# A change to a kernel

A Trainium2 kernel in raw Bass for eight cores. Each change is traced through the code before it is run; then its result is given, and at the end why.

## The inputs

From the reference program:

~~~python
D_MODEL = 1024
BATCH = 8
SEQ = 2048
DEPTH = 4
DEC_BATCH = 128
DEC_SEQ = 4
PAST_LEN = 16384
D_MIX = D_MODEL
D_POOL = D_MIX // 4
POOL_WINDOWS = (2, 4, 8, 16)
POOL_GROUPS = len(POOL_WINDOWS)
POOL_GC = D_POOL // POOL_GROUPS
POOL_PAST = max(POOL_WINDOWS) - 1
D_SCONV = (D_MIX - D_POOL) // 2
D_CCONV = D_MIX - D_POOL - D_SCONV
SCONV_K = 3
CCONV_K = 31
FFN_K = 3
D_FF = ((8 * D_MODEL // 3 + 127) // 128) * 128
D_IN = D_POOL + 3 * D_SCONV + 2 * D_CCONV
EPS = 1e-6
def setup_inputs(seed: int = 0) -> dict:
    key = jax.random.key(seed)
    ks = iter(jax.random.split(key, 32))
    def nrm(shape, s):
        return jax.random.normal(next(ks), shape, jnp.float32) * s
    return {
        "x_prompt": nrm((BATCH, SEQ, D_MODEL), 1.0),
        "x_sample": nrm((DEC_BATCH, DEC_SEQ, D_MODEL), 1.0),
        "c_prompt": nrm((BATCH, D_MODEL), 1.0),
        "c_sample": nrm((DEC_BATCH, D_MODEL), 1.0),
        "state_pool": nrm((DEPTH, DEC_BATCH, POOL_PAST, D_POOL), 1.0),
        "state_sconv": nrm((DEPTH, DEC_BATCH, SCONV_K - 1, D_SCONV), 1.0),
        "state_cconv": nrm((DEPTH, DEC_BATCH, CCONV_K - 1, D_CCONV), 0.5),
        "state_ffn": nrm((DEPTH, DEC_BATCH, FFN_K - 1, 2 * D_FF), 1.0),
        "w_ada": nrm((DEPTH, D_MODEL, 6 * D_MODEL), 0.5 * D_MODEL ** -0.5),
        "b_ada": nrm((DEPTH, 6 * D_MODEL), 0.01),
        "g_mix_pre": 1.0 + nrm((DEPTH, D_MODEL), 0.05),
        "g_mix_post": 1.0 + nrm((DEPTH, D_MODEL), 0.05),
        "g_ffn_pre": 1.0 + nrm((DEPTH, D_MODEL), 0.05),
        "g_ffn_post": 1.0 + nrm((DEPTH, D_MODEL), 0.05),
        "w_in": nrm((DEPTH, D_MODEL, D_IN), D_MODEL ** -0.5),
        "pool_w": nrm((DEPTH, POOL_GROUPS, POOL_GC, POOL_GC), POOL_GC ** -0.5),
        "pool_scale": 1.0 + nrm((DEPTH, D_POOL), 0.1),
        "sconv_w": nrm((DEPTH, SCONV_K, D_SCONV), SCONV_K ** -0.5),
        "cconv_w": nrm((DEPTH, CCONV_K, D_CCONV), CCONV_K ** -0.5),
        "cconv_b": nrm((DEPTH, D_CCONV), 0.01),
        "cln_g": 1.0 + nrm((DEPTH, D_CCONV), 0.05),
        "cln_b": nrm((DEPTH, D_CCONV), 0.01),
        "w_out": nrm((DEPTH, D_MIX, D_MODEL), D_MIX ** -0.5),
        "w_up": nrm((DEPTH, D_MODEL, 2 * D_FF), D_MODEL ** -0.5),
        "ffn_conv_w": nrm((DEPTH, FFN_K, 2 * D_FF), FFN_K ** -0.5),
        "w_down": nrm((DEPTH, D_FF, D_MODEL), D_FF ** -0.5),
    }
~~~

## The kernel

This version passes the check below. Parts that the changes do not touch are left out, as marked.

~~~python
import numpy as np
import concourse.bass as bass
import concourse.mybir as mybir
from concourse.bass_utils import run_bass_kernel_spmd
F32 = mybir.dt.float32
BF16 = mybir.dt.bfloat16
AF = mybir.ActivationFunctionType
ALU = mybir.AluOpType
NCORES = 8
D = 1024
KC = 8
DEPTH = 4
SEQ = 2048
NS = 64
DP, DS, DC, DFF = 256, 384, 384, 2816
DIN = 2176
NFC = 44
NPAIR = 22
EPS = 1e-6
NPC = 512
NPIECE = SEQ // NPC
NCOL = NPC + NS
HP, HS, HC, HF = 15, 2, 30, 2
RPW = NPC + 28
OT_P, OT_S = 0, 2 * (HP + NS)
OT_C = OT_S + 3 * (HS + 32)
OT_F = OT_C + 3 * (HC + NS)
NOT = OT_F + NFC * (HF + 32)
PO = {}
# ... lines 30 to 35 left out
NPT = _o
NWS = 5
WSLOT = 1536
NUPB, NACC, NTN, NSQ = 6, 8, 4, 3
WIN_PARTS = (("gb", 1792, 384), ("ga", 1408, 384), ("up", 0, 256), ("hb", 256, 384), ("cg", 1024, 384), ("bg", 640, 384))
def segs_of(q):
    return ("p", "s") if q == NPIECE - 1 else ("p",)
def ncols(seg):
    return NPC if seg == "p" else NS
class Done:
    def __init__(self, nc, name, known, step=1):
        self.sem, self.name, self.step, self.known = nc.alloc_semaphore(name), name, step, known
        self.value, self.made = 0, {}
    def inc(self, key):
        self.value += self.step
        self.made[key] = self.value
        return self.sem
    def at(self, key):
        if self.known is None:
            return self.made.get(key, self.step)
        return self.known[self.name][key]
class Queue:
    def __init__(self, engine):
        self.engine, self.past = engine, {}
    def wait_ge(self, done, key):
        v = done.at(key)
        if self.past.get(done.name, 0) < v:
            self.engine.wait_ge(done.sem, v)
            self.past[done.name] = v
class Banks:
    def __init__(self, banks):
        self.banks, self.groups, self.of = banks, [], {}
    def take(self, g):
        n = len(self.groups)
        self.of[g] = self.banks[n % len(self.banks)]
        self.groups.append(g)
        return self.of[g], (self.groups[n - len(self.banks)] if n >= len(self.banks) else None)
def program(nc, known):
    def din(name, shape):
        return nc.dram_tensor(name, list(shape), F32, kind="ExternalInput").ap()
    def dout(name, shape):
        return nc.dram_tensor(name, list(shape), F32, kind="ExternalOutput").ap()
# ... lines 78 to 91 left out
    gl_d = nc.dram_tensor("gated_rows", [3, 128, HC + NPC], BF16).ap()
    gls_d = nc.dram_tensor("gated_rows_s", [3, 128, 16 * (HC + 4)], BF16).ap()
# ... lines 94 to 99 left out
    arena = nc.alloc_sbuf_tensor("arena", [128, nwords], F32)
    psum = nc.alloc_psum_tensor("psum", [128, 4096], F32)
    top = [0]
    def alloc(words):
        lo = top[0]
        top[0] += words
        assert top[0] <= nwords, top[0]
        return lo
    def at(lo, words, dt=F32):
        ap = arena[:, lo:lo + words]
        return ap if dt == F32 else ap.bitcast(dt)
    def new(words, dt=F32):
        return at(alloc(words), words, dt)
    def chunks(lo, n, dt):
        full = at(lo, n * (NCOL if dt == F32 else NCOL // 2), dt).rearrange("p (c n) -> p c n", c=n)
        return {"full": full, "p": [full[:, c, 0:NPC] for c in range(n)], "s": [full[:, c, NPC:NCOL] for c in range(n)],
                "sall": full[:, :, NPC:NCOL]}
# ... lines 117 to 119 left out
    X = chunks(x_lo, KC, F32)
    H = chunks(hc_lo, KC, BF16)
    CAT = chunks(hc_lo + KC * NCOL // 2, KC, BF16)
    FF = chunks(hc_lo, KC, F32)
    MX = chunks(a_lo, KC, F32)
    AA = chunks(a_lo, NPAIR, BF16)
    WR_lo = [alloc(WSLOT) for _ in range(NWS)]
    PT = new(DEPTH * NPT).rearrange("p (l n) -> p l n", l=DEPTH)
    DVA = [new(6 * KC * 17).rearrange("p (w c s) -> p w c s", w=6, c=KC) for _ in range(DEPTH)]
# ... lines 129 to 132 left out
    PW = new(DEPTH * 2 * 64, BF16).rearrange("p (l c n) -> p l c n", l=DEPTH, c=2)
    CIN = new(KC * 17)
    CT = new(KC * 17 // 2, BF16).rearrange("p (k s) -> p k s", k=KC)
    RS = {"p": new(NPC), "s": new(NS)}
    SQ = [new(NPC // 2, BF16) for _ in range(NSQ)]
    TN = [new(NCOL) for _ in range(NTN)]
    HALO_P = [new(2 * HP).rearrange("p (c n) -> p c n", c=2) for _ in range(DEPTH)]
    HALO_S = [new(3 * HS).rearrange("p (c n) -> p c n", c=3) for _ in range(DEPTH)]
    HALO_C = [new(3 * HC // 2, BF16).rearrange("p (c n) -> p c n", c=3) for _ in range(DEPTH)]
    HALO_F = [new(NFC * HF // 2, BF16).rearrange("p (c r) -> p c r", c=NFC) for _ in range(DEPTH)]
    MODT = new(48 * 17).rearrange("p (c s) -> p c s", c=48)
    UPSP = new(2 * 16 * HP).rearrange("p (c b r) -> p c b r", c=2, r=HP)
    ZSP = new(3 * 16 * HS).rearrange("p (c b r) -> p c b r", c=3, r=HS)
    UPS = new(NFC * 16 * HF // 2, BF16).rearrange("p (c b r) -> p c b r", c=NFC, b=16)
    OT = new(NOT)
    TAIL_P = OT[:, OT_P:OT_S].rearrange("p (c n) -> p c n", c=2)
    TAIL_S = OT[:, OT_S:OT_C].rearrange("p (c n) -> p c n", c=3)
    GT = OT[:, OT_C:OT_F].rearrange("p (c n) -> p c n", c=3)
    FST = OT[:, OT_F:NOT].rearrange("p (c n) -> p c n", c=NFC)
    def padded(lo, hist, dt):
        n = hist + NPC + 16 * (hist + 4)
        ap = at(lo, n if dt == F32 else n // 2, dt)
        return ap[:, 0:hist + NPC], ap[:, hist + NPC:n].rearrange("p (b j) -> p b j", j=hist + 4)
    GLS = [new(8 * (HC + 4), BF16).rearrange("p (b j) -> p b j", j=HC + 4) for _ in range(3)]
# ... lines 157 to 161 left out
    PLS = [new(NCOL // 2, BF16) for _ in range(2)]
    ZB = [padded(alloc(zw_), HS, F32) for _ in range(2)]
    GL = [(new((HC + NPC) // 2, BF16), GLS[c]) for c in range(3)]
    VB = new(3 * NCOL).rearrange("p (c n) -> p c n", c=3)
    vq_lo = alloc(3 * NCOL)
    VQ = at(vq_lo, 3 * NCOL).rearrange("p (c n) -> p c n", c=3)
    GATE = [at(vq_lo + i * NCOL, NCOL) for i in range(2)]
    CA = at(vq_lo + 2 * NCOL, NCOL)
    LNM, LNR = new(512), new(512)
    CW = new(96 * 16, BF16).rearrange("p (k n) -> p k n", k=96)
    RP = [new(4 * RPW // 2, BF16).rearrange("p (g n) -> p g n", g=4) for _ in range(3)]
    RPS = [at(hc_lo + i * 2 * 16 * (HC + 4), 2 * 16 * (HC + 4), BF16).rearrange("p (g n) -> p g n", g=4) for i in range(2)]
    m_hi = top[0]
    top[0] = m_lo
    UPB = [padded(alloc((HF + NPC + 16 * (HF + 4)) // 2), HF, BF16) for _ in range(NUPB)]
    ACC = [new(NCOL) for _ in range(NACC)]
    top[0] = max(top[0], m_hi)
    bank = [psum[:, i * 512:(i + 1) * 512] for i in range(8)]
    ring = Banks([bank[i] for i in (0, 1, 2, 3, 4, 6)])
    STAT = {"p": bank[5], "s": bank[7][:, 0:NS]}
    def pcol(l, name, idx):
        o = PO[name] + idx
        return PT[:, l, o:o + 1]
    def dvc(l, w, k):
        return DVA[l][:, w, k, 0:1]
    def per_token(l, w):
        return DVA[l][:, w, :, 1:17].unsqueeze(3).to_broadcast([128, KC, 16, 4])
    def by4(ap):
        return ap.rearrange("p (b j) -> p b j", j=4)
    pe_done, act_done, dve_done = Done(nc, "pe_done", known), Done(nc, "act_done", known), Done(nc, "dve_done", known)
# ... lines 192 to 197 left out
    ot_out = {part: Done(nc, f"ot_out_{part}", known, 16) for part in "pscf"}
# ... lines 199 to 205 left out
    wh_in = [[Done(nc, f"wh_in{i}_{g}", known, 16) for g in range(2)] for i in range(NWS)]
# ... lines 207 to 211 left out
    def plan_mod(l, blk):
        wplan.append((("ada", l, blk), wada_d[l, blk], KC, 384, ("mod", l, blk)))
# ... lines 214 to 216 left out
        seg = segs_of(q)[-1]
# ... lines 218 to 228 left out
    windex = {e[0]: i for i, e in enumerate(wplan)}
    def wview(key):
        i = windex[key]
        nk, n = wplan[i][2], wplan[i][3]
        return at(WR_lo[i % NWS], nk * n // 2, BF16).rearrange("p (k c) -> p k c", k=nk)
    def whalf(key, g):
        return at(WR_lo[windex[key] % NWS] + g * 512, 512, BF16).rearrange("p (k c) -> p k c", k=KC)
    def norms(q):
        return [(l, q, which) for l in range(DEPTH) for which in ("pre0", "post0", "pre1", "post1")]
# ... lines 238 to 247 left out
    def sq_buf(key):
        return SQ[sq_index[key] % NSQ][:, 0:ncols(key[1])]
    FREED_BY = {"mod": dve_done, "hb": act_done, "cg": dve_done, "bg": dve_done, "gb": act_done, "ga": dve_done, "up": act_done,
                "cv": act_done, "pm": act_done, "ln1": dve_done, "ln2": dve_done, "o0": act_done, "o1": act_done, "u": act_done}
    def pe_program():
        def take(g):
            out, before = ring.take(g)
            if before is not None:
                pe.wait_ge(FREED_BY[before[0]], ("free", before))
            return out
        def wait_weights(key):
            pe.wait_ge(w_in[windex[key] % NWS], key)
        def group(g, seg, nk, lhs, rhs, split=None):
            out = take(g)
            for k in range(nk):
                if split and k == split[0]:
                    split[1]()
                ins = nc.tensor.matmul(out[:, 0:ncols(seg)], lhsT=lhs(k), rhs=rhs(k), start=(k == 0), stop=(k == nk - 1))
            ins.then_inc(pe_done.inc(g), 1)
        def stat(n, seg, k):
            pe.wait_ge(act_done, ("sq", n, seg, k))
            if k == 0 and n in norm_before and (seg == "p" or "s" in segs_of(norm_before[n][1])):
                pe.wait_ge(act_done, ("ln", norm_before[n], seg))
            nc.tensor.matmul(STAT[seg], lhsT=ones_b, rhs=sq_buf((n, seg, k)), start=(k == 0), stop=(k == KC - 1)
                             ).then_inc(pe_done.inc(("st", n, seg, k)), 1)
        def mod_block(l, blk):
            wait_weights(("ada", l, blk))
            pe.wait_ge(act_done, ("ct",))
            wv, out = wview(("ada", l, blk)), take(("mod", l, blk))
            for j in range(3):
                for k in range(KC):
                    ins = nc.tensor.matmul(out[:, j * 17:(j + 1) * 17], lhsT=wv[:, k, j * 128:(j + 1) * 128], rhs=CT[:, k, :],
                                           start=(k == 0), stop=(k == KC - 1))
            ins.then_inc(pe_done.inc(("mod", l, blk)), 1)
        def wait_h(l, q, sub, ks):
            for k in ks:
                pe.wait_ge(act_done, ("h", l, q, sub, k))
        def out_proj(l, q, sub, nk, src, wname):
            n = (l, q, f"post{sub}")
            for mo in range(KC):
                key = (wname, l, q, mo)
                wait_weights(key)
                wv = wview(key)
                for seg in segs_of(q):
                    split = None
                    if sub == 0 and mo == 0:
                        for c in range(2):
                            pe.wait_ge(act_done, ("cat", l, q, c, seg))
                        for c in range(2, 5):
                            pe.wait_ge(dve_done, ("cat", l, q, c, seg))
                        for c in range(5, 8):
                            pe.wait_ge(act_done, ("cat", l, q, c, seg))
                    if sub == 1 and mo == 0 and seg == "p":
                        pe.wait_ge(dve_done, ("a", l, q, 15))
                        split = (16, lambda: pe.wait_ge(dve_done, ("a", l, q, NPAIR - 1)))
                    group((f"o{sub}", l, q, mo, seg), seg, nk, lambda k: wv[:, k, :], lambda k: src[seg][k], split)
                if mo:
                    for seg in segs_of(q):
                        stat(n, seg, mo - 1)
            for seg in segs_of(q):
                stat(n, seg, KC - 1)
        def mix(l, q):
            segs = segs_of(q)
            for seg in segs:
                for k in range(KC):
                    stat((l, q, "pre0"), seg, k)
            def project(name, c, first=False):
                wait_weights((name, l, q))
                wv = wview((name, l, q))
                for seg in segs:
                    split = None
                    if first and seg == "p":
                        wait_h(l, q, 0, range(4))
                        split = (4, lambda: wait_h(l, q, 0, range(4, KC)))
                    if first and seg == "s":
                        pe.wait_ge(dve_done, ("hs", l, q, 0))
                    group((name, l, q, c, seg), seg, KC, lambda k: wv[:, k, c * 128:(c + 1) * 128], lambda k: H[seg][k], split)
            for c in range(3):
                project("gb", c, first=(c == 0))
                project("ga", c)
            for ch in range(2):
                project("up", ch)
            for c in range(3):
                project("hb", c)
                project("cg", c)
                project("bg", c)
            for c in range(3):
                pe.wait_ge(dve_done, ("cw", l, q))
                for seg in segs:
                    if seg == "p":
                        pe.wait_ge(rp_in[c], ("rp", l, q, c))
                    else:
                        pe.wait_ge(rps_in[c % 2], ("rps", l, c))
                    out = take(("cv", l, q, c, seg))
                    for i in range(8):
                        for g in range(4):
                            if seg == "p":
                                rhs = RP[c][:, g, 4 * i:4 * i + NPC]
                            else:
                                rhs = RPS[c % 2][:, g].rearrange("p (b j) -> p b j", j=HC + 4)[:, :, 4 * i:4 * i + 4]
                            ins = nc.tensor.matmul(out[32 * g:32 * g + 32, 0:ncols(seg)], lhsT=CW[:, (c * 4 + g) * 8 + i, :], rhs=rhs,
                                                   start=(i == 0), stop=(i == 7))
                    ins.then_inc(pe_done.inc(("cv", l, q, c, seg)), 1)
            for ch in range(2):
                pe.wait_ge(pw_in, ("pw", 1))
                for seg in segs:
                    pe.wait_ge(dve_done, ("pls", l, q, ch, seg))
                    group(("pm", l, q, ch, seg), seg, 1, lambda k: PW[:, l, ch, :],
                          lambda k: PLS[ch][:, 0:NPC] if seg == "p" else PLS[ch][:, NPC:NCOL])
            for seg in segs:
                o, n = (0, NPC) if seg == "p" else (NPC, NS)
                pe.wait_ge(act_done, ("vb", l, q, 2, seg))
                group(("ln1", l, q, seg), seg, 3, lambda k: ones_f, lambda k: VB[:, k, o:o + n])
                pe.wait_ge(act_done, ("vq", l, q, 2, seg))
                group(("ln2", l, q, seg), seg, 3, lambda k: ones_f, lambda k: VQ[:, k, o:o + n])
            out_proj(l, q, 0, KC, CAT, "wo")
        def ffn(l, q):
            segs = segs_of(q)
            for seg in segs:
                for k in range(KC):
                    stat((l, q, "pre1"), seg, k)
            for j in range(NPAIR):
                for gv in range(2):
                    pe.wait_ge(wh_in[windex[("wu", l, q, j)] % NWS][gv], ("wu", l, q, j))
                    wv = whalf(("wu", l, q, j), gv)
                    for seg in segs:
                        split = None
                        if j == 0 and gv == 0 and seg == "p":
                            wait_h(l, q, 1, range(4))
                            split = (4, lambda: wait_h(l, q, 1, range(4, KC)))
                        if j == 0 and gv == 0 and seg == "s":
                            pe.wait_ge(dve_done, ("hs", l, q, 1))
                        group(("u", l, q, j, gv, seg), seg, KC, lambda k: wv[:, k, :], lambda k: H[seg][k], split)
                if q == 0 and l + 1 < DEPTH and j < 16:
                    mod_block(l + 1, j)
            out_proj(l, q, 1, NPAIR, AA, "wd")
        pe.wait_ge(dve_done, ("ones",))
        for blk in range(16):
            mod_block(0, blk)
        for q in range(NPIECE):
            for l in range(DEPTH):
                mix(l, q)
                ffn(l, q)
    def act_program():
        def run(out, in_, func, **kw):
            return nc.scalar.activation(out=out, in_=in_, func=func, **kw)
        def square(n, seg, k, src):
            i = sq_index[(n, seg, k)]
            if i >= NSQ:
                n0, s0, k0 = sq_order[i - NSQ]
                act.wait_ge(pe_done, ("st", n0, s0, k0))
            return run(sq_buf((n, seg, k)), src, AF.Square)
        def root(n, seg):
            act.wait_ge(pe_done, ("st", n, seg, KC - 1))
            if n in norm_before:
                act.wait_ge(dve_done, ("rs_read", norm_before[n], "p"))
            run(RS[seg], STAT[seg], AF.Ln, bias=float(D * EPS)).then_inc(act_done.inc(("ln", n, seg)), 1)
            act.wait_ge(act_done, ("ln", n, seg))
            run(RS[seg], RS[seg], AF.Exp, scale=-0.5).then_inc(act_done.inc(("rs", n, seg)), 1)
        def prenorm(l, q, sub):
            n = (l, q, f"pre{sub}")
# ... lines 409 to 429 left out
        def out_proj(l, q, sub, dst):
            n = (l, q, f"post{sub}")
            for mo in range(KC):
                for seg in segs_of(q):
                    g = (f"o{sub}", l, q, mo, seg)
                    act.wait_ge(pe_done, g)
                    src = ring.of[g][:, 0:ncols(seg)]
                    if seg == "p":
                        run(dst[seg][mo], src, AF.Identity, scale=dvc(l, 3 * sub + 2, mo)).then_inc(act_done.inc(("y", n, mo, seg)), 1)
                    else:
                        run(dst[seg][mo], src, AF.Copy).then_inc(act_done.inc(("y", n, mo, seg)), 1)
                    square(n, seg, mo, src).then_inc(act_done.inc(("sq", n, seg, mo)), 1)
                    act_done.made[("free", g)] = act_done.value
            for seg in segs_of(q):
                root(n, seg)
        def mix(l, q):
            segs, last = segs_of(q), q == NPIECE - 1
            prenorm(l, q, 0)
            def gate(name, i, c, func, scale=1.0):
                if i >= 2:
                    act.wait_ge(dve_done, ("gate_read", l, q, i - 2, segs[-1]))
                for seg in segs:
                    g = (name, l, q, c, seg)
                    act.wait_ge(pe_done, g)
                    dst = GATE[i % 2][:, 0:NPC] if seg == "p" else GATE[i % 2][:, NPC:NCOL]
                    run(dst, ring.of[g][:, 0:ncols(seg)], func, scale=scale).then_inc(act_done.inc(("free", g)), 1)
            for c in range(3):
                gate("gb", c, c, AF.Tanh, 0.5)
            for ch in range(2):
                if ch:
                    act.wait_ge(dve_done, ("up_read", l, q, 0))
                for seg in segs:
                    g = ("up", l, q, ch, seg)
                    act.wait_ge(pe_done, g)
                    if seg == "p":
                        run(UPx[0][:, HP:HP + NPC], ring.of[g], AF.Copy).then_inc(act_done.inc(("free", g)), 1)
                    else:
                        run(UPx[1][:, :, HP:HP + 4], by4(ring.of[g][:, 0:NS]), AF.Copy).then_inc(act_done.inc(("free", g)), 1)
            for c in range(3):
                gate("hb", 3 + c, c, AF.Copy)
            act.wait_ge(dve_done, ("cat", l, q, 4, segs[-1]))
            for c in range(3):
                for seg in segs:
                    g = ("cv", l, q, c, seg)
                    o, n = (0, NPC) if seg == "p" else (NPC, NS)
                    act.wait_ge(pe_done, g)
                    run(VB[:, c, o:o + n], ring.of[g][:, 0:n], AF.Identity, bias=pcol(l, "cconv_b", c)
                        ).then_inc(act_done.inc(("vb", l, q, c, seg)), 1)
                    act_done.made[("free", g)] = act_done.value
                    act.wait_ge(act_done, ("vb", l, q, c, seg))
                    run(VQ[:, c, o:o + n], VB[:, c, o:o + n], AF.Square).then_inc(act_done.inc(("vq", l, q, c, seg)), 1)
            for ch in range(2):
                for seg in segs:
                    g = ("pm", l, q, ch, seg)
                    act.wait_ge(pe_done, g)
                    run(CAT[seg][ch], ring.of[g][:, 0:ncols(seg)], AF.Identity, scale=pcol(l, "pool_scale", ch)
                        ).then_inc(act_done.inc(("cat", l, q, ch, seg)), 1)
                    act_done.made[("free", g)] = act_done.value
            for seg in segs:
                o, n = (0, NPC) if seg == "p" else (NPC, NS)
                act.wait_ge(dve_done, ("lnv", l, q, seg))
                run(LNR[:, 0:n], LNR[:, 0:n], AF.Ln, bias=float(EPS)).then_inc(act_done.inc(("lnl", l, q, seg)), 1)
                act.wait_ge(act_done, ("lnl", l, q, seg))
                run(LNR[:, 0:n], LNR[:, 0:n], AF.Exp, scale=-0.5).then_inc(act_done.inc(("lnr", l, q, seg)), 1)
                for c in range(3):
                    act.wait_ge(dve_done, ("ln", l, q, c, seg))
# ... lines 496 to 498 left out
        def ffn(l, q):
            segs, first, last = segs_of(q), q == 0, q == NPIECE - 1
            prenorm(l, q, 1)
            for j in range(NPAIR):
                for gv in range(2):
# ... lines 504 to 507 left out
                        act.wait_ge(dve_done, ("tap", l, q, i - NUPB, segs[-1]))
                    if j >= NACC // 2:
                        act.wait_ge(dve_done, ("a", l, q, j - NACC // 2))
                    if not first:
                        if i == 0:
                            act.wait_ge(act_done, ("halo_f", l, q - 1))
                        run(U[:, 0:HF], HALO_F[l][:, ci, :], AF.Copy)
                    g = ("u", l, q, j, gv, "p")
                    act.wait_ge(pe_done, g)
                    src = ring.of[g]
                    if first and i == 0:
                        act.wait_ge(dve_done, ("zero_f", l))
                    run(U[:, HF:HF + NPC], src, AF.Copy).then_inc(act_done.inc(("uc", l, q, i)), 1)
                    run(acc[:, 0:NPC], src, AF.Identity, scale=pcol(l, "ffn_conv_w", 2 * NFC + ci)
                        ).then_inc(act_done.inc(("acc", l, q, i, "p")), 1)
                    act_done.made[("free", g)] = act_done.value
                    if not last:
                        act.wait_ge(act_done, ("uc", l, q, i))
                        ins = run(HALO_F[l][:, ci, :], U[:, NPC:NPC + HF], AF.Copy)
                        if i == 2 * NPAIR - 1:
                            ins.then_inc(act_done.inc(("halo_f", l, q)), 1)
                    if "s" in segs:
                        gs = ("u", l, q, j, gv, "s")
                        act.wait_ge(pe_done, gs)
                        o4 = by4(ring.of[gs][:, 0:NS])
                        if i == 0:
                            act.wait_ge(stf_in, ("stf", l))
                        run(Us[:, :, 0:HF], UPS[:, ci], AF.Copy)
                        run(Us[:, :, HF:HF + 4], o4, AF.Copy)
                        run(acc[:, NPC:NCOL], ring.of[gs][:, 0:NS], AF.Identity, scale=pcol(l, "ffn_conv_w", 2 * NFC + ci)
                            ).then_inc(act_done.inc(("acc", l, q, i, "s")), 1)
                        if i == 0 and l:
                            act.wait_ge(ot_out["f"], ("f", l - 1))
                        run(FST[:, ci, 0:HF], src[:, NPC - HF:NPC], AF.Copy)
                        run(FST[:, ci, HF:HF + 32].rearrange("p (j b) -> p j b", j=2), o4[:, :, 2:4].rearrange("p b j -> p j b"),
                            AF.Copy).then_inc(act_done.inc(("fst", l, j, gv)), 1)
                        act_done.made[("free", g)] = act_done.value
                        act_done.made[("free", gs)] = act_done.value
                nn = NCOL if "s" in segs else NPC
                acc = ACC[(2 * j) % NACC]
                act.wait_ge(dve_done, ("tap", l, q, 2 * j, segs[-1]))
                run(acc[:, 0:nn], acc[:, 0:nn], AF.Silu).then_inc(act_done.inc(("silu", l, q, j)), 1)
            out_proj(l, q, 1, FF)
        act.wait_ge(pt_in, ("pt",))
        act.wait_ge(cc_in, ("cc",))
        run(CT, CIN.rearrange("p (k s) -> p k s", k=KC), AF.Silu).then_inc(act_done.inc(("ct",)), 1)
        for q in range(NPIECE):
            for l in range(DEPTH):
                mix(l, q)
                ffn(l, q)
    def dve_program():
        v = nc.vector
        def per_token_rs():
            return RS["s"].unsqueeze(1).to_broadcast([128, KC, NS])
        def prenorm(l, q, sub):
# ... lines 563 to 570 left out
            if "s" in segs_of(q):
# ... lines 572 to 579 left out
                v.tensor_tensor(out=H["sall"].rearrange("p k (b j) -> p k b j", j=4), in0=t4, in1=per_token(l, 3 * sub + 1), op=ALU.add
                                ).then_inc(dve_done.inc(("hs", l, q, sub)), 1)
        def postnorm(l, q, sub, src):
            n = (l, q, f"post{sub}")
            for seg in segs_of(q):
                dve.wait_ge(act_done, ("rs", n, seg))
            for k in range(KC):
                if k < NTN:
                    dve.wait_ge(act_done, ("h", l, q, sub, KC - NTN + k))
                dve.wait_ge(act_done, ("y", n, k, "p"))
                v.tensor_tensor(out=TN[k % NTN][:, 0:NPC], in0=src["p"][k], in1=RS["p"], op=ALU.mult).then_inc(dve_done.inc(("t", n, k)), 1)
                dve_done.made[("rs_read", n, "p")] = dve_done.value
                dve.wait_ge(dve_done, ("t", n, k))
# ... lines 593 to 595 left out
            if "s" in segs_of(q):
                dve.wait_ge(act_done, ("y", n, KC - 1, "s"))
                t = TN[0][:, 0:KC * NS].rearrange("p (k n) -> p k n", k=KC)
                t4 = t.rearrange("p k (b j) -> p k b j", j=4)
                v.tensor_tensor(out=t, in0=src["sall"], in1=per_token_rs(), op=ALU.mult).then_inc(dve_done.inc(("ts", n, 0)), 1)
                dve_done.made[("rs_read", n, "p")] = dve_done.value
                dve.wait_ge(dve_done, ("ts", n, 0))
                v.tensor_tensor(out=t4, in0=t4, in1=per_token(l, 3 * sub + 2), op=ALU.mult).then_inc(dve_done.inc(("ts", n, 1)), 1)
                dve.wait_ge(dve_done, ("ts", n, 1))
                v.tensor_tensor(out=X["sall"], in0=X["sall"], in1=t, op=ALU.add).then_inc(dve_done.inc(("x", l, q, sub, 0, "s")), 1)
                for k in range(1, KC):
                    dve_done.made[("x", l, q, sub, k, "s")] = dve_done.value
        def taps(l, q):
            o = PO["cconv_w"]
            v.tensor_tensor(out=CW, in0=eye32.unsqueeze(1).to_broadcast([128, 96, 32]),
                            in1=PT[:, l, o:o + 96].unsqueeze(2).to_broadcast([128, 96, 32]), op=ALU.mult)
            for c in range(3):
                ins = v.memset(RP[c][96:128, :, RPW - 1:RPW], 0.0)
            ins.then_inc(dve_done.inc(("cw", l, q)), 1)
        def mod_block(l, blk):
            g = ("mod", l, blk)
            dve.wait_ge(pe_done, g)
            o = PO["b_ada"] + blk * 3
            v.tensor_tensor(out=MODT[:, blk * 3:blk * 3 + 3, :], in0=ring.of[g][:, 0:51].rearrange("p (c s) -> p c s", c=3),
                            in1=PT[:, l, o:o + 3].unsqueeze(2).to_broadcast([128, 3, 17]), op=ALU.add).then_inc(dve_done.inc(("free", g)), 1)
        def mod_finish(l):
            dve.wait_ge(dve_done, ("free", ("mod", l, 15)))
            dv = DVA[l]
            for sub, (gpre, gpost) in enumerate((("g_mix_pre", "g_mix_post"), ("g_ffn_pre", "g_ffn_post"))):
# ... lines 625 to 636 left out
        def mix(l, q):
# ... lines 638 to 640 left out
            for c in range(3):
                G, Gs = GL[c]
                if first:
                    v.memset(G[:, 0:HC], 0.0)
                else:
                    v.tensor_copy(out=G[:, 0:HC], in_=HALO_C[l][:, c, :])
                g = ("ga", l, q, c, "p")
                sg = GATE[c % 2]
                dve.wait_ge(pe_done, g)
                dve.wait_ge(act_done, ("free", ("gb", l, q, c, "p")))
                v.scalar_tensor_tensor(out=G[:, HC:HC + NPC], in0=sg[:, 0:NPC], scalar=1.0, in1=ring.of[g], op0=ALU.add, op1=ALU.mult
                                ).then_inc(dve_done.inc(("glu", l, q, c)), 1)
                dve_done.made[("free", g)] = dve_done.value
                dve_done.made[("gate_read", l, q, c, "p")] = dve_done.value
                if not last:
                    dve.wait_ge(dve_done, ("glu", l, q, c))
                    v.tensor_copy(out=HALO_C[l][:, c, :], in_=G[:, NPC:NPC + HC]).then_inc(dve_done.inc(("halo_c", l, q, c)), 1)
                else:
                    gs = ("ga", l, q, c, "s")
                    dve.wait_ge(pe_done, gs)
                    dve.wait_ge(act_done, ("free", ("gb", l, q, c, "s")))
                    a4, s4 = by4(ring.of[gs][:, 0:NS]), by4(sg[:, NPC:NCOL])
                    dve.wait_ge(stc_in, ("stc", l, 2))
                    v.tensor_scalar(out=Gs[:, :, 0:HC], in0=Gs[:, :, 0:HC], scalar1=2.0, scalar2=None, op0=ALU.mult)
                    v.scalar_tensor_tensor(out=Gs[:, :, HC:HC + 4], in0=s4, scalar=1.0, in1=a4, op0=ALU.add, op1=ALU.mult
                                           ).then_inc(dve_done.inc(("glus", l, q, c)), 1)
                    if c == 0 and l:
                        dve.wait_ge(ot_out["c"], ("c", l - 1))
                    v.scalar_tensor_tensor(out=GT[:, c, 0:HC], in0=sg[:, NPC - HC:NPC], scalar=1.0, in1=ring.of[g][:, NPC - HC:NPC],
                                           op0=ALU.add, op1=ALU.mult)
                    v.scalar_tensor_tensor(out=GT[:, c, HC:HC + NS].rearrange("p (j b) -> p j b", j=4), in0=s4.rearrange("p b j -> p j b"),
                                           scalar=1.0, in1=a4.rearrange("p b j -> p j b"), op0=ALU.add, op1=ALU.mult
                                           ).then_inc(dve_done.inc(("tail_c2", l, c)), 1)
                    dve.wait_ge(dve_done, ("tail_c2", l, c))
                    v.tensor_scalar(out=GT[:, c, :], in0=GT[:, c, :], scalar1=0.5, scalar2=None, op0=ALU.mult
                                    ).then_inc(dve_done.inc(("tail_c", l, c)), 1)
                    dve_done.made[("free", g)] = dve_done.value
                    dve_done.made[("free", gs)] = dve_done.value
                    dve_done.made[("gate_read", l, q, c, "p")] = dve_done.value
                    dve_done.made[("gate_read", l, q, c, "s")] = dve_done.value
            for ch in range(2):
                if first:
                    v.memset(UPx[0][:, 0:HP], 0.0).then_inc(dve_done.inc(("uph", l, q, ch)), 1)
                else:
                    v.tensor_copy(out=UPx[0][:, 0:HP], in_=HALO_P[l][:, ch, :]).then_inc(dve_done.inc(("uph", l, q, ch)), 1)
                dve.wait_ge(dve_done, ("uph", l, q, ch))
                dve.wait_ge(act_done, ("free", ("up", l, q, ch, "p")))
                if not last:
                    v.tensor_copy(out=HALO_P[l][:, ch, :], in_=UPx[0][:, NPC:NPC + HP]).then_inc(dve_done.inc(("halo_p", l, q, ch)), 1)
                if "s" in segs:
                    dve.wait_ge(stp_in, ("stp", l))
                    v.tensor_copy(out=UPx[1][:, :, 0:HP], in_=UPSP[:, ch]).then_inc(dve_done.inc(("ups", l, q, ch)), 1)
                    dve_done.made[("upsp_read", l, ch)] = dve_done.value
                    dve.wait_ge(dve_done, ("ups", l, q, ch))
                    dve.wait_ge(act_done, ("free", ("up", l, q, ch, "s")))
                for seg in segs:
                    e, w1, w2 = (UPx[0], W1[0], W2[0]) if seg == "p" else (UPx[1], W1[1], W2[1])
                    n = HP + (NPC if seg == "p" else 4)
                    def cut(ap, a, b):
                        return ap[:, a:b] if seg == "p" else ap[:, :, a:b]
# ... lines 701 to 709 left out
                    for half, ws in ((0, w1), (1, w2)):
# ... lines 711 to 715 left out
                        else:
                            ins = v.scalar_tensor_tensor(out=PLS[ch][pr, 0:NPC], in0=ws[pr, HP:n], scalar=iw, in1=e[pr, HP:n],
                                                         op0=ALU.mult, op1=ALU.subtract)
                            if first:
                                ins.then_inc(dve_done.inc(("pls0", l, ch, half)), 1)
                                v.tensor_tensor(out=TN[half][pr, 0:HP], in0=ws[pr, HP:2 * HP], in1=invcnt[pr, ch, :], op=ALU.mult
                                                ).then_inc(dve_done.inc(("plst", l, ch, half)), 1)
                                dve.wait_ge(dve_done, ("plst", l, ch, half))
                                ins = v.tensor_tensor(out=PLS[ch][pr, 0:HP], in0=TN[half][pr, 0:HP], in1=e[pr, HP:2 * HP], op=ALU.subtract)
                    ins.then_inc(dve_done.inc(("pls", l, q, ch, seg)), 1)
                    dve_done.made[("up_read", l, q, ch)] = dve_done.value
                if last:
                    if ch == 0 and l:
                        dve.wait_ge(ot_out["p"], ("p", l - 1))
                    v.tensor_copy(out=TAIL_P[:, ch, 0:HP], in_=UPx[0][:, NPC:NPC + HP])
                    v.tensor_copy(out=TAIL_P[:, ch, HP:HP + NS].rearrange("p (j b) -> p j b", j=4),
                                  in_=UPx[1][:, :, HP:HP + 4].rearrange("p b j -> p j b")).then_inc(dve_done.inc(("tail_p", l, ch)), 1)
                    dve_done.made[("up_read", l, q, ch)] = dve_done.value
            for c in range(3):
# ... lines 735 to 739 left out
                g = ("cg", l, q, c, "p")
                dve.wait_ge(pe_done, g)
                dve.wait_ge(act_done, ("free", ("hb", l, q, c, "p")))
                v.tensor_tensor(out=Z[:, HS:HS + NPC], in0=ring.of[g], in1=GATE[(3 + c) % 2][:, 0:NPC], op=ALU.mult
                                ).then_inc(dve_done.inc(("z", l, q, c)), 1)
                dve_done.made[("free", g)] = dve_done.value
                dve_done.made[("gate_read", l, q, 3 + c, "p")] = dve_done.value
                if "s" in segs:
                    gs = ("cg", l, q, c, "s")
                    dve.wait_ge(sts_in, ("sts", l))
                    v.tensor_copy(out=Zs[:, :, 0:HS], in_=ZSP[:, c])
                    dve.wait_ge(pe_done, gs)
                    dve.wait_ge(act_done, ("free", ("hb", l, q, c, "s")))
                    v.tensor_tensor(out=Zs[:, :, HS:HS + 4], in0=by4(ring.of[gs][:, 0:NS]), in1=by4(GATE[(3 + c) % 2][:, NPC:NCOL]), op=ALU.mult
                                    ).then_inc(dve_done.inc(("zs", l, q, c)), 1)
# ... lines 755 to 773 left out
                if last:
                    if c == 0 and l:
                        dve.wait_ge(ot_out["s"], ("s", l - 1))
                    v.tensor_copy(out=TAIL_S[:, c, 0:HS], in_=Z[:, NPC:NPC + HS])
                    v.tensor_copy(out=TAIL_S[:, c, HS:HS + 32].rearrange("p (j b) -> p j b", j=2),
                                  in_=Zs[:, :, HS + 2:HS + 4].rearrange("p b j -> p j b")).then_inc(dve_done.inc(("tail_s", l, c)), 1)
                for seg in segs:
                    g = ("bg", l, q, c, seg)
                    dve.wait_ge(pe_done, g)
                    dve.wait_ge(dve_done, ("ca", l, q, c, seg, 2))
                    v.tensor_tensor(out=CAT[seg][2 + c], in0=ring.of[g][:, 0:ncols(seg)],
# ... lines 785 to 787 left out
            for seg in segs:
                o, n = (0, NPC) if seg == "p" else (NPC, NS)
                s1, s2, t = ring.of[("ln1", l, q, seg)][:, 0:n], ring.of[("ln2", l, q, seg)][:, 0:n], TN[2][:, 0:n]
                dve.wait_ge(pe_done, ("ln1", l, q, seg))
                v.tensor_scalar(out=LNM[:, 0:n], in0=s1, scalar1=1.0 / DC, scalar2=None, op0=ALU.mult
                                ).then_inc(dve_done.inc(("free", ("ln1", l, q, seg))), 1)
                dve.wait_ge(dve_done, ("free", ("ln1", l, q, seg)))
                v.tensor_tensor(out=t, in0=LNM[:, 0:n], in1=LNM[:, 0:n], op=ALU.mult).then_inc(dve_done.inc(("lnt", l, q, seg)), 1)
                dve.wait_ge(dve_done, ("lnt", l, q, seg))
                dve.wait_ge(pe_done, ("ln2", l, q, seg))
                v.scalar_tensor_tensor(out=LNR[:, 0:n], in0=s2, scalar=1.0 / DC, in1=t, op0=ALU.mult, op1=ALU.subtract
                                       ).then_inc(dve_done.inc(("lnv", l, q, seg)), 1)
# ... lines 800 to 807 left out
        def ffn(l, q):
            segs, first = segs_of(q), q == 0
            prenorm(l, q, 1)
            if first:
                for U, _ in UPB:
                    ins = v.memset(U[:, 0:HF], 0.0)
                ins.then_inc(dve_done.inc(("zero_f", l)), 1)
            for j in range(NPAIR):
                for gv in range(2):
# ... lines 817 to 843 left out
        dve.wait_ge(dve_done, ("id0",))
        v.tensor_scalar(out=eye, in0=eye, scalar1=0.0, scalar2=None, op0=ALU.is_equal).then_inc(dve_done.inc(("id1",)), 1)
        dve.wait_ge(dve_done, ("id1",))
        v.tensor_tensor(out=eye[:, 0:64], in0=eye[:, 0:64], in1=eye[:, 64:128], op=ALU.add).then_inc(dve_done.inc(("id2",)), 1)
        dve.wait_ge(dve_done, ("id2",))
        v.tensor_tensor(out=eye[:, 0:32], in0=eye[:, 0:32], in1=eye[:, 32:64], op=ALU.add).then_inc(dve_done.inc(("id3",)), 1)
        dve.wait_ge(dve_done, ("id3",))
        v.tensor_scalar(out=eye32, in0=eye[:, 0:32], scalar1=0.5, scalar2=None, op0=ALU.mult).then_inc(dve_done.inc(("eye",)), 1)
        v.memset(PW, 0.0).then_inc(dve_done.inc(("pw0",)), 1)
        v.memset(ones_b, 1.0)
        v.memset(ones_f, 1.0).then_inc(dve_done.inc(("ones",)), 1)
        for ch in range(2):
            for half in range(2):
# ... lines 857 to 860 left out
                for t in range(w - 1):
                    ins = v.memset(invcnt[pr, ch, t:t + 1], 1.0 / (t + 1))
        ins.then_inc(dve_done.inc(("invcnt",)), 1)
        dve.wait_ge(dve_done, ("invcnt",))
        dve.wait_ge(pt_in, ("pt",))
# ... lines 866 to 880 left out
        for i, (key, src, nk, n, _) in enumerate(wplan):
# ... lines 882 to 909 left out
        def fours(l, q, c):
            sp.wait_ge(gl_out[c], ("gl", l, q, c))
            for t in range(4):
                n = RPW - (t == 3)
                nc.sync.dma_start(out=RP[c][32 * t:32 * t + 32, :, 0:n], in_=gl_d[c].rearrange("(g p) n -> p g n", g=4)[:, :, t:t + n]
                                  ).then_inc(rp_in[c].inc(("rp", l, q, c)), 16)
        before = None
# ... lines 917 to 984 left out
def build():
    known = program(bass.Bass("TRN2", target_bir_lowering=False), None)
    nc = bass.Bass("TRN2", target_bir_lowering=False)
    program(nc, known)
    return nc
_NC = None
def kernel(x_prompt, x_sample, c_prompt, c_sample, state_pool, state_sconv, state_cconv, state_ffn,
# ... lines 992 to 998 left out
    def taps_by_four(w):
        w = np.concatenate([w, np.zeros((1, DC), np.float32)], axis=0)
        return w.reshape(8, 4, 3, 4, 32).transpose(2, 3, 0, 1, 4).reshape(96, 128)
    rows = []
    for l in range(DEPTH):
        parts = [f(b_ada)[l].reshape(48, 128), f(g_mix_pre)[l].reshape(8, 128), f(g_mix_post)[l].reshape(8, 128),
                 f(g_ffn_pre)[l].reshape(8, 128), f(g_ffn_post)[l].reshape(8, 128), f(pool_scale)[l].reshape(2, 128),
                 f(sconv_w)[l].reshape(9, 128), taps_by_four(f(cconv_w)[l]), f(cconv_b)[l].reshape(3, 128),
                 f(cln_g)[l].reshape(3, 128), f(cln_b)[l].reshape(3, 128), f(ffn_conv_w)[l].reshape(132, 128)]
        rows.append(np.concatenate(parts, axis=0))
# ... lines 1009 to 1020 left out
    def old_rows(state, sl, nc_, room=0):
        s = state[:, sl]
        s = s.reshape(DEPTH, 16, s.shape[2], nc_, 128).transpose(0, 4, 3, 1, 2)
        if room:
            s = np.concatenate([s, np.zeros(s.shape[:4] + (room,), np.float32)], axis=4)
        return lay(s).reshape(DEPTH, 128, -1)
# ... lines 1027 to 1039 left out
    if _NC is None:
        _NC = build()
    res = run_bass_kernel_spmd(_NC, in_maps, core_ids=list(range(NCORES)))
    R = [{k: np.asarray(v) for k, v in res.results[i].items()} for i in range(NCORES)]
# ... lines 1044 to 1058 left out
    outs = [yp, ys] + [np.stack(a, 1) for a in new_p] + [np.concatenate(a, 1) for a in new_s]
    return tuple(lay(o.astype(np.float32)) for o in outs)
~~~

## The check

Each version is built for the chip and then run in the instruction-level simulator with its race detector on. The run must end, and the outputs must be finite and agree with the reference within bounds. A version can fail by a data race, a semaphore race, a deadlock, NaN or inf, wrong values, a read of memory that it has not written, or a refusal by the build. The simulator fills memory that was never written with NaN and refuses most reads of bytes that still belong to an earlier tile. The race detector takes semaphore waits and drains, with what follows from them, as order. Queue order serves between TensorE's matmuls and transposes, except in the row-tile case below; on another engine it does not order a compute instruction's write after an earlier compute instruction's read, whatever the distance. It also counts as data races, when nothing orders them, two engines on one PSUM bank and 32-partition quadrant, reads included; two matmuls from different row tiles of one tiling mode into one bank and quadrant; and two Pool instructions in which different Q7 cores both read or both write the same 16 partitions, the cores being counted from each operand's start partition. A wait on an engine's compute instruction covers its earlier compute instructions. Most reads of SBUF or PSUM bytes last written under another tensor's name are refused, padding included.

## Change 1, to the kernel above

~~~diff
--- before.py
+++ after.py
@@ -264,6 +264,14 @@
                     split[1]()
                 ins = nc.tensor.matmul(out[:, 0:ncols(seg)], lhsT=lhs(k), rhs=rhs(k), start=(k == 0), stop=(k == nk - 1))
             ins.then_inc(pe_done.inc(g), 1)
+        def first_groups(l, q, sub, parts):
+            outs = [take(g) for g, lhs in parts]
+            for k in range(KC):
+                wait_h(l, q, sub, (k,))
+                for (g, lhs), out in zip(parts, outs):
+                    ins = nc.tensor.matmul(out, lhsT=lhs(k), rhs=H["p"][k], start=(k == 0), stop=(k == KC - 1))
+                    if k == KC - 1:
+                        ins.then_inc(pe_done.inc(g), 1)
         def stat(n, seg, k):
             pe.wait_ge(act_done, ("sq", n, seg, k))
             if k == 0 and n in norm_before and (seg == "p" or "s" in segs_of(norm_before[n][1])):
@@ -311,26 +319,25 @@
             for seg in segs:
                 for k in range(KC):
                     stat((l, q, "pre0"), seg, k)
-            def project(name, c, first=False):
+            def weights(name, c):
                 wait_weights((name, l, q))
                 wv = wview((name, l, q))
+                return lambda k: wv[:, k, c * 128:(c + 1) * 128]
+            def project(name, c, seg):
+                group((name, l, q, c, seg), seg, KC, weights(name, c), lambda k: H[seg][k])
+            first_groups(l, q, 0, [((name, l, q, c, "p"), weights(name, c)) for c in range(3) for name in ("gb", "ga")])
+            if "s" in segs:
+                pe.wait_ge(dve_done, ("hs", l, q, 0))
+                for c in range(3):
+                    project("gb", c, "s")
+                    project("ga", c, "s")
+            for ch in range(2):
                 for seg in segs:
-                    split = None
-                    if first and seg == "p":
-                        wait_h(l, q, 0, range(4))
-                        split = (4, lambda: wait_h(l, q, 0, range(4, KC)))
-                    if first and seg == "s":
-                        pe.wait_ge(dve_done, ("hs", l, q, 0))
-                    group((name, l, q, c, seg), seg, KC, lambda k: wv[:, k, c * 128:(c + 1) * 128], lambda k: H[seg][k], split)
+                    project("up", ch, seg)
             for c in range(3):
-                project("gb", c, first=(c == 0))
-                project("ga", c)
-            for ch in range(2):
-                project("up", ch)
-            for c in range(3):
-                project("hb", c)
-                project("cg", c)
-                project("bg", c)
+                for name in ("hb", "cg", "bg"):
+                    for seg in segs:
+                        project(name, c, seg)
             for c in range(3):
                 pe.wait_ge(dve_done, ("cw", l, q))
                 for seg in segs:
@@ -366,18 +373,19 @@
             for seg in segs:
                 for k in range(KC):
                     stat((l, q, "pre1"), seg, k)
+            def weights(j, gv):
+                pe.wait_ge(wh_in[windex[("wu", l, q, j)] % NWS][gv], ("wu", l, q, j))
+                wv = whalf(("wu", l, q, j), gv)
+                return lambda k: wv[:, k, :]
+            first_groups(l, q, 1, [(("u", l, q, j, gv, "p"), weights(j, gv)) for j in range(3) for gv in range(2)])
             for j in range(NPAIR):
                 for gv in range(2):
-                    pe.wait_ge(wh_in[windex[("wu", l, q, j)] % NWS][gv], ("wu", l, q, j))
-                    wv = whalf(("wu", l, q, j), gv)
                     for seg in segs:
-                        split = None
-                        if j == 0 and gv == 0 and seg == "p":
-                            wait_h(l, q, 1, range(4))
-                            split = (4, lambda: wait_h(l, q, 1, range(4, KC)))
-                        if j == 0 and gv == 0 and seg == "s":
+                        if j < 3 and seg == "p":
+                            continue
+                        if j == 0 and gv == 0:
                             pe.wait_ge(dve_done, ("hs", l, q, 1))
-                        group(("u", l, q, j, gv, seg), seg, KC, lambda k: wv[:, k, :], lambda k: H[seg][k], split)
+                        group(("u", l, q, j, gv, seg), seg, KC, weights(j, gv), lambda k: H[seg][k])
                 if q == 0 and l + 1 < DEPTH and j < 16:
                     mod_block(l + 1, j)
             out_proj(l, q, 1, NPAIR, AA, "wd")
~~~

### Trace

1. The hunks, in order.
 - Hunk 1 adds `first_groups`. It takes one ring bank per part, then loops k outermost, with one `wait_h` per k and one matmul per part. `pe_done` is incremented at k = 7.
 - Hunk 2 (mix) replaces the six gb/ga prompt projections by one `first_groups` call. On a piece with "s", gb/ga for the sample segment follow. Then come up, hb, cg and bg through `project(name, c, seg)`.
 - Hunk 3 (ffn) computes u groups j = 0..2, gv = 0..1, prompt segment, by `first_groups`. The main loop skips those and still does their "s" groups. Weight waits move into `weights`.
 - Touched: ring banks 0, 1, 2, 3, 4, 6; `pe_done`; `H["p"]`; slots of `WR_lo`.

2. Hunk 1, operands and accumulation. `out` is a whole 512-column bank, `lhsT` is 128 x 128 bf16 and `rhs` is `H["p"][k]`, 512 columns, so each matmul fills exactly one bank. Could six open groups disturb one another? They sit in six different banks. The Trainium skill's page "PSUM — Partial Sum Buffer" states that a starting matmul clears has-written bits only within its own 2 KiB bank, so interleaving by k is sound. STAT uses banks 5 and 7, outside the ring. The increment at k = 7 is on the group's own last matmul; MATMULs complete in program order, so it covers the earlier seven.

3. Hunk 1, the six takes before any matmul. `Banks.take` returns the group six places earlier as `before`. With six parts, each `before` lies in the preceding phase, never among the six themselves. For mix after an ffn these are the o1 groups of mo = 2..7 on a one-segment piece. ACT frees them in `out_proj` by `act_done.made[("free", g)]`, ahead of the next `prenorm`, and that waits on nothing in the new groups. For the first mix they are `("mod", 0, 10..15)`, freed by DVE's `mod_block`. The waits can be met on pieces 0 to 2.

4. Hunk 1, reads of H. `wait_h(l, q, sub, (k,))` precedes each k's matmuls, so k = 0 waits for h 0, k = 4 for h 4 and k = 7 for h 7. After the loop every chunk has been waited for, which covers the later up, hb, cg and bg reads. For the sample segment, `pe.wait_ge(dve_done, ("hs", l, q, 0))` stands before the first "s" projection. No H wait was lost in mix; in ffn the wait for `("hs", l, q, 1)` still fires at j = 0, gv = 0, seg "s".

5. Hunk 2 on pieces 0 to 2, where segs is `("p",)`. The ring sequence is gb0, ga0, gb1, ga1, gb2, ga2, up0, ... `up0` takes gb0's bank and waits for ACT's free of gb0, while `up1` takes ga0's bank and waits for DVE's free of ga0. On `not last`, that free is the `glu` increment, which needs only `pe_done` of ga0 and ACT's gb0, both issued. ACT's `gate` for gb2 waits for `gate_read` of index 0, also made at `glu`. These pieces proceed.

6. Hunk 2 on piece 3, l = 0, where segs is `("p", "s")`. The order of takes is gb0p, ga0p, gb1p, ga1p, gb2p, ga2p, then gb0s, ga0s, gb1s, and so on. The seventh take, gb0s, has `before` = gb0p. ACT's `gate` frees each segment on its own at `.then_inc(act_done.inc(("free", g)), 1)`, right after reading gb0p, so gb0s goes ahead.

7. The eighth take is ga0s, with `before` = ga0p and `FREED_BY["ga"]` = dve_done. PE waits for `("free", ("ga", 0, 3, 0, "p"))`. Which value is that? DVE first sets it at the `glu` increment. In the last-piece branch it is set again, after the `tail_c` increment: `dve_done.made[("free", g)] = dve_done.value`. Because `made` is a dictionary, the later value stays, and the second `program` call reads it through `known`. The late value matches a real need: `GT[:, c, 0:HC]` reads `ring.of[g][:, NPC - HC:NPC]` in that branch.

8. Can DVE reach `tail_c` for c = 0 without ga0s? The branch opens with `gs = ("ga", l, q, c, "s")` and `dve.wait_ge(pe_done, gs)`, before the `glus`, GT and `tail_c` instructions. `pe_done` reaches that value only when PE has run ga0s. PE sits at the take of ga0s, waiting for the `tail_c` value. DVE waits for PE's ga0s; PE waits for DVE's `tail_c`.

9. Could PE's wait be skipped by `Queue.past`? It is skipped only if PE had already waited for an equal or larger `dve_done` value. PE's latest earlier waits are for `("hs", 0, 3, 0)` and for older work, all made in DVE order before the tail of this mix. The wait is emitted. Could some other increment meet it? DVE's queue runs in program order and stands at the `pe_done` wait, and `dve_done` is raised only there. The cycle stays closed on every schedule. In the old order gb0p, gb0s, ga0p, ga0s, the take of ga0s looked back six places to the previous phase, so nothing tied it to ga0p.

10. Hunk 3, the same question. On piece 3 the takes are u(0,0)p, u(0,1)p, u(1,0)p, u(1,1)p, u(2,0)p, u(2,1)p, then u(0,0)s with `before` = u(0,0)p. ACT's final `act_done.made[("free", g)]` for u(0,0)p comes after `act.wait_ge(pe_done, gs)` and the FST copies. PE would wait for ACT and ACT for u(0,0)s. This is a second cycle of the same shape, met after the first.

11. Hunk 3 on pieces 0 to 2: `first_groups` holds three wu slots of five. On piece 0 the ada blocks share the weight ring; their place in `wplan` and the release waits in `pool_program` are left out, so that prefetch cannot be settled here. On pieces 1 and 2 the seventh u group takes u(0,0)p's bank, whose free comes from the `acc` increment with no sample wait. The PSUM reads stay ordered behind `pe_done` of their own groups.

12. Weighing. The accumulation, H waits and prompt-only pieces hold on the printed lines. The fault met first is at piece 3, layer 0: PE's take for ga0s waits for a release that DVE makes only after ga0s is finished, certain on every schedule. The u groups repeat it later. The left-out wplan and pool_program lines could only bring a stall earlier. The forecast is a run that never ends.

Verdict before the run: it deadlocks (chance of passing: 3 in 100).

### Result

The version deadlocked.

~~~text
DeadlockException: Deadlock detected!
simulate(): machine quiescent with 5 timeline(s) still parked — deadlock:
  Core 0: PE waits for DVE, DVE waits for PE.
  Core 0: PE is stuck at I-14395 (EventSemaphore, just before kernel.py:265): dve_done (Sem102) is 2633 and must be >= 2636. DVE I-36637 (TensorScalarPtr, kernel.py:673) would add 1, but comes 4 instructions after I-36633, where DVE is stuck; 1374 more instructions would add to it.
  Core 0: DVE is stuck at I-36633 (EventSemaphore, just before kernel.py:672): pe_done (Sem100) is 1479 and must be >= 1480. PE I-14403 (Matmult, kernel.py:265) would add 1, but comes 8 instructions after I-14395, where PE is stuck; 904 more instructions would add to it.
  Core 0: ACT is stuck at I-28027 (EventSemaphore, just before kernel.py:401): pe_done (Sem100) is 1479 and must be >= 1481. PE I-14403 (Matmult, kernel.py:265) would add 1, but comes 8 instructions after I-14395, where PE is stuck; 904 more instructions would add to it.
  Core 0: PL is stuck at I-41114 (EventSemaphore, just before kernel.py:916): pe_done (Sem100) is 1479 and must be >= 1483. PE I-14403 (Matmult, kernel.py:265) would add 1, but comes 8 instructions after I-14395, where PE is stuck; 904 more instructions would add to it.
  Core 0: SP is stuck at I-42009 (EventSemaphore, just before kernel.py:950): dve_done (Sem102) is 2633 and must be >= 2637. DVE I-36637 (TensorScalarPtr, kernel.py:673) would add 1, but comes 4 instructions after I-36633, where DVE is stuck; 1374 more instructions would add to it.
~~~

## Trying a fix

Steps 7 and 8 found this cycle, and step 10 its twin in ffn. PE's 2636 is the tail_c increment that frees ga0p; DVE's 1480 is ga0s.

~~~diff
--- before.py
+++ after.py
@@ -326,10 +326,15 @@
             def project(name, c, seg):
                 group((name, l, q, c, seg), seg, KC, weights(name, c), lambda k: H[seg][k])
-            first_groups(l, q, 0, [((name, l, q, c, "p"), weights(name, c)) for c in range(3) for name in ("gb", "ga")])
+            heads = 2 if "s" in segs else 3
+            first_groups(l, q, 0, [((name, l, q, c, "p"), weights(name, c)) for c in range(heads) for name in ("gb", "ga")])
             if "s" in segs:
                 pe.wait_ge(dve_done, ("hs", l, q, 0))
-                for c in range(3):
+                for c in range(heads):
                     project("gb", c, "s")
                     project("ga", c, "s")
+                for c in range(heads, 3):
+                    for name in ("gb", "ga"):
+                        for seg in segs:
+                            project(name, c, seg)
             for ch in range(2):
                 for seg in segs:
@@ -378,9 +383,10 @@
                 wv = whalf(("wu", l, q, j), gv)
                 return lambda k: wv[:, k, :]
-            first_groups(l, q, 1, [(("u", l, q, j, gv, "p"), weights(j, gv)) for j in range(3) for gv in range(2)])
+            heads = 2 if "s" in segs else 3
+            first_groups(l, q, 1, [(("u", l, q, j, gv, "p"), weights(j, gv)) for j in range(heads) for gv in range(2)])
             for j in range(NPAIR):
                 for gv in range(2):
                     for seg in segs:
-                        if j < 3 and seg == "p":
+                        if j < heads and seg == "p":
                             continue
                         if j == 0 and gv == 0:
~~~

On piece 3 the takes become gb0p, ga0p, gb1p, ga1p, gb0s, ga0s, gb1s, ga1s. The eighth looks back to ga0p, whose ga0s is already issued; every later take also looks back to a completed pair. The u groups follow the same count. Pieces 0 to 2 keep six groups. The last gb and ga groups still end with the sample segment, as weight release likely expects. A race hidden so far remains the main risk. Chance of passing: 88 in 100.

The patched version passed the check.

The passing run shows that both phases on piece 3 finish in the simulator; it was not run on a chip. The patch cures the cycle, giving up the third pair's interleaving on that piece. Its ffn hunk was not tested alone. "as weight release likely expects" is a guess at left-out lines.

## Why change 1 failed

The rule comes from the code: `made` keeps the last value recorded for a key, and `take` waits for that value before the bank is reused. Before the change, a prompt group and its sample group were taken back to back, so the sample take never evicted its own pair. A chip would hang too, because these are real semaphore waits; the Trainium skill's "Debugging Trainium Hangs" lists unsatisfiable waits as a cause.

The trace in hindsight. The forecast was right. Steps 6 to 8 decided it and hold.

Piece 3, layer 0 recounts: 64 mod blocks, 12 times 116 increments, 16 statistics, six first groups and gb0s make 1479.

Step 10's second cycle, in the u groups, is in the printed code but was not reached, since the first cycle stops PE. The patched version does not have it: on piece 3 its `first_groups` call takes four u groups, so u(0,0)s and u(0,1)s get the two remaining banks before any u group is evicted.

Step 11 left the weight prefetch of piece 0 open on left-out lines. The run reached piece 3, which settles that no stall came there.

To carry over. When a reorder changes the order in which groups take the banks of a ring, look for each take at the last place that records the release of the group it evicts. Check that the releasing engine does not first wait for the group being taken.
